# A change to a kernel

A Trainium2 kernel in raw Bass. Each change is traced through the code before it is run; then its result is given, and at the end why.

## The inputs

From the reference program:

~~~python
D_MODEL = 1024
BATCH = 1
SEQ = 2048
DEPTH = 1
N_MIXERS = 3
NORM_EPS = 1e-6
RW_HEAD = 64
RW_HEADS = D_MODEL // RW_HEAD
RW_WIDTH = RW_HEADS * RW_HEAD
RW_DECAY_RANK = 64
RW_AAA_RANK = 64
RW_VRES_RANK = 32
RW_GN_EPS = 64e-5
SSD_EXPAND = 2
SSD_WIDTH = SSD_EXPAND * D_MODEL
SSD_HEAD = 64
SSD_HEADS = SSD_WIDTH // SSD_HEAD
SSD_GROUPS = 8
SSD_STATE = 128
SSD_CONV = 4
SSD_CHUNK = 128
SSD_CONV_DIM = SSD_WIDTH + 2 * SSD_GROUPS * SSD_STATE
SB_HEAD = 64
SB_HEADS = D_MODEL // SB_HEAD
SB_WIDTH = SB_HEADS * SB_HEAD
SB_BLOCK = 128
SB_SCALE = 1.0 / math.sqrt(SB_HEAD)
MIX_WIDTH = D_MODEL
CONV_WIDTH = MIX_WIDTH // 2
ATTN_HEADS = 8
HEAD_DIM = (MIX_WIDTH - CONV_WIDTH) // ATTN_HEADS
ATTN_WIDTH = ATTN_HEADS * HEAD_DIM
CONV_K = 3
DILATED_CONFIGS = ((128, 1), (512, 4), (2048, 16))
Q_BLOCK = 128
NUM_BUCKETS = 32
MAX_DISTANCE = 1024
EPS = 1e-6
NEG = -1e30
_drawn_inputs = setup_inputs
def setup_inputs(seed=0):
    out = dict(first_inputs(seed))
    for name, value in second_inputs(seed + 1).items():
        if name != "x":
            out[name + "_2"] = value
    return out
def setup_inputs(seed=0):
    import zlib
    import numpy as np
    out = dict(_drawn_inputs(seed))
    spreads = {}
    factors = {'l0_w_up': 4.522,
     'l0_gn_b': 8.0,
     'conv_b_2': 8.0,
     'q_norm_w_2': 8.0,
     'k_norm_w_2': 8.0,
     'rel_bias_2': 3.568}
    for name, (base, spread) in spreads.items():
        noise = np.random.default_rng([zlib.crc32(name.encode()), seed]).standard_normal(out[name].shape)
        drawn = base * np.exp(spread * noise) if base else spread * noise
        out[name] = __import__('jax').numpy.asarray(drawn.astype(out[name].dtype))
    for name, factor in factors.items():
        out[name] = (out[name] * factor).astype(out[name].dtype)
    return out
~~~

## The kernel

This version passes the check below. Parts that the changes do not touch are left out, as marked.

~~~python
import math
from contextlib import ExitStack
import numpy as np
import concourse.bass as bass
from concourse import mybir
F32 = mybir.dt.float32
F16 = mybir.dt.float16
ALU = mybir.AluOpType
ACT = mybir.ActivationFunctionType
AX = mybir.AxisListType
ds = bass.ds
T = 2048
D = 1024
KT = D // 128
# ... lines 15 to 32 left out
def firm_wait(eng, sem, value, passed):
    eng.wait_ge(sem, value)
    eng.sem_inc(passed, 1)
class Place:
    def __init__(self, eng, sems, per, t, ahead=1, lag=0):
        self.eng, self.sems, self.per, self.t, self.ahead, self.sent = eng, sems, per, t, ahead, {}
        self.lag = lag
        self.firm = False
    def settle(self):
        self.firm = True
    def back(self, steps, name, k):
        per = self.per[name]
        value = self.t * per + ((self.ahead - steps - self.lag) * per + (per if k is None else k))
        if self.firm and not isinstance(value, int):
            firm_wait(self.eng, self.sems[name], value, self.sems["passed"])
        else:
            self.eng.wait_ge(self.sems[name], value)
    def need(self, name, k=None):
        self.back(0, name, k)
    def prev1(self, name, k=None):
        self.back(1, name, k)
    def prev(self, name, k=None):
        self.back(self.ahead, name, k)
    def did(self, ins, name, by=1):
        ins.then_inc(self.sems[name], by)
        self.firm = False
        self.sent[name] = self.sent.get(name, 0) + by
    def end(self):
        for n, k in self.sent.items():
            assert k == self.per[n], (n, k)
def norm_phase(nc, name, src, h, gain, ones):
    NB = T // 512
    with ExitStack() as c:
# ... lines 66 to 83 left out
        def _(act):
            for b in range(NB):
                for k in range(KT):
# ... lines 87 to 91 left out
                    act.activation(sq[n % 4][:], h[:, k, 512 * b:512 * b + 512], ACT.Square).then_inc(squared, 1)
            for b in range(NB):
                act.wait_ge(meaned, b + 1)
                act.activation(rstd[:, 512 * b:512 * b + 512], var[:, 512 * b:512 * b + 512],
                               ACT.Sqrt).then_inc(rooted, 1)
# ... lines 97 to 104 left out
        def _(dve):
            for b in range(NB):
                dve.wait_ge(summed, KT * (b + 1))
                dve.tensor_scalar(var[:, 512 * b:512 * b + 512], total[b][:], 1.0 / D, EPS,
                                  ALU.mult, ALU.add).then_inc(meaned, 1)
            for b in range(NB):
                col = slice(512 * b, 512 * b + 512)
                dve.wait_ge(rooted, b + 1)
                dve.reciprocal(var[:, col], rstd[:, col]).then_inc(inverted, 1)
# ... lines 114 to 117 left out
def rwkv_projections(nc, h, vec, w_in, w_up, a_up, proj):
    with ExitStack() as c:
        sems = Semaphores(nc, c)
        def sb(n, shape, dt=F32):
            return c.enter_context(nc.sbuf_tensor(f"pj_{n}", shape, dt))
# ... lines 123 to 155 left out
        def _(dve):
            for q in range(6):
                for hv in range(2):
                    if q > 0:
                        dve.wait_ge(s_mm, uses(q - 1, hv))
                    for k in range(KT):
# ... lines 162 to 164 left out
                        dve.scalar_tensor_tensor(xs[hv][:, k, :], diff[n % 2][:], vec[:, m:m + 1],
                                                 h[:, k, hv * HALF + 1:hv * HALF + HALF + 1],
                                                 ALU.mult, ALU.add).then_inc(s_xs, 1)
        @block.sync
        def _(sp):
            def load(i, n2):
                col = (n2 // KT) * D + ((n2 * 2 + i) % KT) * 128
                sp.dma_start(w[i][:], w_cols[:, :, ds(col, 128)]).then_inc(s_w[i], 16)
# ... lines 173 to 262 left out
CHUNK = 64
NCH = 128 // CHUNK
RW_HEADS = 16
RW_N = 64
DECAY = math.exp(-0.5)
# ... lines 268 to 271 left out
C_AT, _at = {}, 0
for _n, _w in C_WIDTHS.items():
    C_AT[_n] = _at
    _at += _w
C_TOTAL = _at
def shape_constants():
# ... lines 278 to 293 left out
    spread = np.concatenate([head == 2 * j + t // RW_N for j in range(KT)], 1)
# ... lines 295 to 297 left out
RW_PER = dict(
    in_r=16, in_k=16, in_v=16, in_g=16, in_sw=16, in_a=16,
    scan=1, exps=2, dec=1, kkr=1, ksq=1, ksum=1, kroot=1, kclamp=1, kinv=1, kspread=1, kk=1, am=1, kp=1, at=1, rt=1, b=1, bt=1, kt=1,
    rk=1, trans=8, tok=8, amat=16, amat_sb=16, lmat=4, lmat_sb=4, l_hi=4, l_lo=4, lt16=4,
# ... lines 302 to 306 left out
def rwkv_recurrence(nc, proj, yT, vec, consts):
    with ExitStack() as c:
        sems = Semaphores(nc, c)
        def sb(n, shape, dt=F32):
            return c.enter_context(nc.sbuf_tensor(f"rw_{n}", shape, dt))
        S = {n: sems.new(f"rw_{n}") for n in (*RW_PER, "passed")}
        s_init, s_const = sems.new("rw_init"), sems.new("rw_const")
        cst = sb("cst", [128, C_TOTAL])
        tile = [128, KT, 128]
        r_in, k_in, v_in, g_in, sw_in, a_in = (sb(n, tile) for n in ("r", "k", "v", "g", "sw", "a"))
        inputs = dict(r=r_in, k=k_in, v=v_in, g=g_in, sw=sw_in, a=a_in)
        csum = sb("csum", tile)
        pe1 = sb("pe1", [128, KT, NCH, CHUNK + 1])
        dec = sb("dec", [128, KT, NCH])
        pinv = sb("pinv", tile)
        kkr, tmp, am = (sb(n, tile) for n in ("kkr", "tmp", "am"))
        yraw, yn, ysq, bv = (sb(n, tile) for n in ("yraw", "yn", "ysq", "bv"))
        ar = sb("ar", [128, KT, 256])
        bt, kt, rk, ybuf = (sb(n, tile) for n in ("bt", "kt", "rk", "ybuf"))
        tok = [sb(f"tok{i}", tile) for i in range(4)]
        v_tok, b_tok, k_tok, a_tok = tok
        amat = sb("amat", [128, 2, KT, 512])
# ... lines 329 to 334 left out
        t1, u0, utok = (sb(n, [128, 2, KT, RW_N]) for n in ("t1", "u0", "utok"))
# ... lines 336 to 340 left out
        kinv, yinv = (sb(n, [32, 128]) for n in ("kinv", "yinv"))
        PS = c.enter_context(nc.psum_tensor("rw_ps", [128, 8, 512], F32))
        def bc(v):
            return vec[:, V[v]:V[v] + KT].unsqueeze(2).to_broadcast(tile)
# ... lines 345 to 350 left out
        def sel_t(j):
            at = C_AT["selectT"] + 128 * j
            return cst[0:32, at:at + 128]
        def four_of(a):
            return a.unsqueeze(1).to_broadcast(four)
        def rows(g):
            return slice(RW_N * g, RW_N * (g + 1))
        def bank(b, w=128):
            return PS[:, b, :].rearrange("p (j w) -> p j w", w=w)
        def two(b, w=128):
            return PS[:, b:b + 2, :].rearrange("p b (j w) -> p (b j) w", w=w)
# ... lines 362 to 365 left out
        def product(hf, l, g):
            return hf * 10 + (l - 1) * 2 + g + 1
        block = c.enter_context(nc.Block())
        p_view = proj.rearrange("q (j p) t -> q p j t", p=128)
# ... lines 370 to 403 stand in the diff
            run(sp, step)
            sp.wait_ge(S["stored"], 16 * (TILES + 1))
        @block.gpsimd
        def _(pool):
            pool.wait_ge(s_const, 16)
            pool.memset(pe1[:, :, :, 0:1], 1.0).then_inc(s_init, 1)
# ... lines 410 to 416 left out
            def split_l(f, hf):
                for g in range(2):
                    G = 2 * hf + g + 1
                    f.settle()
                    f.need("lmat_sb", G)
# ... lines 422 to 432 stand in the diff
                    f.did(pool.tensor_tensor(bt[:], kkr[:], a_in[:], ALU.mult), "b")
                    split_l(f, 0)
                    f.need("kp")
                    f.need("in_r")
                    f.prev("bonus")
                    f.did(pool.tensor_tensor(rk[:], r_in[:], am[:], ALU.mult), "rk")
                if b:
                    b.need("gsig")
                    b.did(pool.tensor_tensor(ybuf[:], g_in[:], ybuf[:], ALU.mult), "gs")
                    b.need("yn")
# ... lines 443 to 448 stand in the diff
        @block.scalar
        def _(act):
# ... lines 451 to 457 stand in the diff
                for l in range(6):
                    for g in range(2):
                        f.need("xy", level(hf, l, g))
                        act.copy(x16[g][:], bank(XB[g]))
                        f.did(act.copy(y16[g][:], bank(YB[g])), "xy_sb")
                    if hf == 0 and l == 1 and b:
                        b.need("yc")
                        b.did(act.activation(ysq[:], yn[:], ACT.Square), "ysq")
                    if hf == 0 and l == 3 and b:
                        std(b)
                    if hf == 1 and l == 0:
                        t1_copy(f, 0)
                    if hf == 1 and l == 1:
                        u0_copy(f, 0)
                    if hf == 1 and l == 2:
# ... lines 473 to 478 stand in the diff
            def std(b):
                b.need("var")
                b.prev("yspread")
                b.did(act.activation(yinv[:], PS[0:32, 6, 0:128], ACT.Sqrt, bias=gneps[:], scale=1.0 / RW_N), "ystd")
            def t1_copy(f, hf):
                f.need("t1", hf + 1)
                f.did(act.copy(t1[:, :, 4 * hf:4 * hf + 4, :], PS[:, 0, :].rearrange(heads_of, g=2, w=RW_N)), "t1_sb")
            def u0_copy(f, hf):
                f.need("u0", hf + 1)
                f.did(act.copy(u0[:, :, 4 * hf:4 * hf + 4, :], PS[:, 1, :].rearrange(heads_of, g=2, w=RW_N)), "u0_sb")
# ... lines 489 to 508 stand in the diff
                    b.prev("yc")
                    b.did(act.copy(yraw[:], two(4)), "y_sb")
                    b.need("m_sb")
                    b.did(act.copy(mst[0][:], mst[2][:]), "m_copy")
                if f:
                    for i in range(8):
                        f.need("trans", i + 1)
                        f.did(act.copy(tok[i // 2][:, 4 * (i % 2):4 * (i % 2) + 4, :], bank(TRB[i % 4])), "tok")
# ... lines 517 to 523 stand in the diff
                    std(b)
                if b:
                    b.need("in_g")
# ... lines 527 to 533 stand in the diff
        @block.vector
        def _(dve):
            dve.wait_ge(s_const, 16)
            dve.wait_ge(s_init, 5 + KT)
            split = "p j (c s) -> p j c s"
            def masked(f, n):
                f.need("amat", n + 1)
                f.did(dve.tensor_tensor(amat[:, n % 2, n // 2, :], PS[:, n % 2, :],
                                        cst[:, C_AT["maskA"]:C_AT["maskA"] + 512], ALU.mult), "amat_sb")
            def u_sum(b, ci):
                s = slice(CHUNK * ci, CHUNK * (ci + 1))
                b.need("u0_sb")
                b.need("u", ci + 1)
                b.did(dve.tensor_tensor(utok[s].rearrange("p g j v -> p g (j v)"), PS[s, 6:8, :],
                                        u0[s].rearrange("p g j v -> p g (j v)"), ALU.add), "u_sb")
            def m_next(b, ci):
                if ci == 0:
# ... lines 551 to 557 left out
                b.did(dve.tensor_tensor(mst[ci + 1][:], mtmp[:], dec[:, :, ci:ci + 1].to_broadcast([128, KT, RW_N]),
                                        ALU.mult), "m_sb")
            def centre(b):
# ... lines 561 to 563 left out
                b.did(dve.scalar_tensor_tensor(yn[:], two(6), -1.0 / RW_N, yraw[:], ALU.mult, ALU.add), "yc")
            def inverse_std(b):
                b.need("ystd")
                b.did(dve.reciprocal(yinv[:], yinv[:]), "yinv")
            def scale(b):
                b.need("yspread")
                b.did(dve.tensor_tensor(yn[:], yn[:], two(6), ALU.mult), "yn")
            def finish(b):
                b.need("yb")
                b.need("bv")
                b.did(dve.tensor_tensor(yn[:], yn[:], bv[:], ALU.add), "ysum")
# ... lines 575 to 581 stand in the diff
                    f.did(dve.tensor_tensor(lmat[g][:], bank(XB[g]), four_of(const("maskL")), ALU.mult), "lmat_sb")
                for l in range(1, 6):
                    for g in range(2):
                        f.need("w", product(hf, l, g))
                        f.did(dve.tensor_tensor(w16[g][:], bank(XB[g]), four_of(const("merge", l)), ALU.mult), "w_sb")
                    if hf == 0 and l == 1 and b:
                        centre(b)
                    if hf == 0 and l < 5:
                        masked(f, 8 + 2 * (l - 1))
                        masked(f, 9 + 2 * (l - 1))
                    if hf == 0 and l == 4 and b:
                        inverse_std(b)
                    if hf == 1 and l == 3 and b:
                        finish(b)
                    if hf == 1 and l == 4:
# ... lines 597 to 665 stand in the diff
        @block.tensor
        def _(pe):
            pe.wait_ge(s_const, 16)
            pe.wait_ge(s_init, 5 + KT)
            def sums_by_head(src):
                for j in range(KT):
                    last = pe.matmul(PS[0:32, 6, 0:128], sel(j), src[:, j, :], start=j == 0, stop=j == KT - 1)
                return last
            def spread(src, at):
                for j in range(KT):
                    last = pe.matmul(two(at)[:, j, :], sel_t(j), src[:], start=True, stop=True)
                return last
            def head_sums(src, at):
                for i in range(2):
                    last = pe.matmul(PS[:, at + i, :], const("headsum"),
                                     src[:, 4 * i:4 * i + 4, :].rearrange("p j s -> p (j s)"), start=True, stop=True)
                return last
            def a_matrices(f, n):
                jj, g = n // 2, n % 2
                R = rows(g)
                if n >= 2:
                    f.need("amat_sb", n - 1)
                pe.matmul(PS[:, g, 0:256], bt[R, jj, :], ar[R, jj, :], start=True, stop=True)
                f.did(pe.matmul(PS[:, g, 256:512], kt[R, jj, :], ar[R, jj, :], start=True, stop=True), "amat")
# ... lines 690 to 706 left out
            def w_tilde(f, hf):
                for g in range(2):
                    for jj in range(4):
                        j = 4 * hf + jj
                        last = pe.matmul(bank(0)[rows(g), jj, :], a_tok[:, j, rows(g)], xt32[:, g, j, :],
                                         start=True, stop=True)
                f.did(last, "wt")
            def u_state(b, ci):
                s = slice(CHUNK * ci, CHUNK * (ci + 1))
                b.settle()
                if ci == 0:
                    b.prev("m_copy")
                else:
                    b.need("m_sb", ci)
                for g in range(2):
                    for j in range(KT):
# ... lines 723 to 745 stand in the diff
                                             start=False, stop=True, skip_group_check=True)
                b.did(last, "y")
            def mean(b):
                b.need("y_sb")
                b.did(head_sums(yraw, 6), "mean")
            def variance(b):
                b.need("ysq")
                b.did(sums_by_head(ysq), "var")
# ... lines 754 to 759 stand in the diff
                    b.need("yn")
# ... lines 761 to 767 stand in the diff
                        last = pe.matmul(bank(XB[g])[:, jj, :], ar[R, 4 * hf + jj, 0:128], bt[R, 4 * hf + jj, :],
                                         start=True, stop=True)
                    f.did(last, "lmat")
                for l in range(6):
                    for g in range(2):
# ... lines 773 to 777 left out
                        for jj in range(4):
                            last = pe.matmul(bank(XB[g])[:, jj, :], lt16[g][:, jj, :], x16[g][:, jj, :],
# ... lines 780 to 783 left out
                    if hf == 0 and 1 <= l < 5:
                        a_matrices(f, 8 + 2 * (l - 1))
                        a_matrices(f, 9 + 2 * (l - 1))
                    if hf == 0 and l == 3 and b:
                        variance(b)
                    if hf == 0 and l == 5 and b:
                        spread_inverse_std(b)
                    if hf == 1 and l == 0:
                        f.need("amat_sb")
                        a_ak_v(f, 0)
                    if hf == 1 and l == 1:
                        u_zero(f, 0)
                    if hf == 1 and l == 2:
                        w_tilde(f, 0)
                    if hf == 1 and l == 3:
                        bonus(f, b)
# ... lines 800 to 805 stand in the diff
                            f.need("lmat_sb", 2 * hf + g + 1)
                            if hf == 1:
                                f.need("yt_sb", g + 1)
                        for jj in range(4):
                            W = w16[g][:, jj, :]
                            X, Y = (x16[g][:, jj, :], y16[g][:, jj, :]) if l else (ident16[:], ident16[:])
                            pe.matmul(bank(XB[g])[:, jj, :], Y, W, start=True, stop=False)
                            pe.matmul(bank(XB[g])[:, jj, :], ident16[:], X, start=False, stop=True)
                            pe.matmul(bank(YB[g])[:, jj, :], W, Y, start=True, stop=False)
                            last = pe.matmul(bank(YB[g])[:, jj, :], ident16[:], Y, start=False, stop=True)
                        f.did(last, "xy")
                for g in range(2):
                    f.need("xy_sb", level(hf, 5, g))
                    f.need("l_lo", 2 * hf + g + 1)
                    for jj in range(4):
                        Y = y16[g][:, jj, :]
                        pe.matmul(bank(XB[g])[:, jj, :], l_hi[g][:, jj, :], Y, start=True, stop=False)
                        pe.matmul(bank(XB[g])[:, jj, :], l_lo[g][:, jj, :], Y, start=False, stop=False)
                        pe.matmul(bank(XB[g])[:, jj, :], negid16[:], Y, start=False, stop=False)
                        last = pe.matmul(bank(XB[g])[:, jj, :], ident16[:], ident16[:], start=False, stop=True)
                    f.did(last, "e")
                for g in range(2):
                    f.need("e_sb", 2 * hf + g + 1)
                    for jj in range(4):
# ... lines 830 to 859 stand in the diff
                        if i >= 4:
                            f.need("tok", i - 3)
                        for jj in range(4):
                            last = pe.transpose(bank(TRB[i % 4])[:, jj, :], src[:, 4 * (i % 2) + jj, 0:128],
# ... lines 864 to 882 stand in the diff
    per = dict(w0=16, w1=16, res0=32, res1=32, out0=32, out1=32, mm=4, sum=4)
    with ExitStack() as c:
        sems = Semaphores(nc, c)
        def sb(n, shape, dt=F32):
            return c.enter_context(nc.sbuf_tensor(f"{name}_{n}", shape, dt))
        S = {n: sems.new(f"{name}_{n}") for n in per}
# ... lines 889 to 897 left out
        def part(dram, c2, i, hv):
            return dram[ds(c2 * 2 + i, 1), :, HALF * hv:HALF * hv + HALF].rearrange("j p t -> p (j t)")
        @block.sync
        def _(sp):
            for n in per:
                sp.sem_inc(S[n], per[n])
# ... lines 904 to 919 left out
        def _(act):
# ... lines 921 to 927 left out
            for hv in range(2):
                act.wait_ge(S[f"out{hv}"], 32 * (KT // 2 + 1))
# ... lines 930 to 963 left out
CW = D // 2
CB = CW // 128
HEADS = 8
DH = 64
def conv_branch(nc, h2, w_in, cvec, y2):
    order = (2, 0, 1, 3)
    per = dict(w0=32, w1=32, mm=8, gc=2, zu=2, tap0=1, tap1=1, tap2=1, gb=2, sig=2, sil=2, yc=1, out=16)
    with ExitStack() as c:
        sems = Semaphores(nc, c)
        def sb(n, shape, dt=F32):
            return c.enter_context(nc.sbuf_tensor(f"cv_{n}", shape, dt))
        S = {n: sems.new(f"cv_{n}") for n in (*per, "passed")}
# ... lines 976 to 986 left out
        READ = {0: ("gc", 0), 1: ("zu", 0), 2: ("gb", 0), 3: ("sil", 0)}
        @block.sync
        def _(sp):
            for n in per:
                sp.sem_inc(S[n], per[n])
# ... lines 992 to 1020 left out
        def _(act):
# ... lines 1022 to 1035 left out
            act.wait_ge(S["out"], 16 * (CB + 1))
# ... lines 1037 to 1069 left out
def attention_projections(nc, h2, w_in, qkv, gains, headsum, z_gate):
    per = dict(w0=16, w1=16, mm=4, sq=4, raw=4, ms=4, var=4, root=4, inv=4, norm=4)
    zper = dict(sig=4, out0=32, out1=32)
    with ExitStack() as c:
        sems = Semaphores(nc, c)
        def sb(n, shape, dt=F32):
            return c.enter_context(nc.sbuf_tensor(f"at_{n}", shape, dt))
        S = {n: sems.new(f"at_{n}") for n in (*per, *zper)}
# ... lines 1078 to 1099 left out
        def _(sp):
            for n in per:
                sp.sem_inc(S[n], per[n])
            for n in zper:
                sp.sem_inc(S[n], zper[n])
# ... lines 1105 to 1116 left out
            for hv in range(2):
                sp.wait_ge(S[f"out{hv}"], 32 * (PAIRS + 1))
# ... lines 1119 to 1161 left out
        def _(dve):
# ... lines 1163 to 1165 left out
            for kind, c2, at in pairs(dve):
                zat = Place(dve, S, zper, c2)
                for i in range(2):
                    for hv in range(2):
# ... lines 1170 to 1174 left out
                        if kind == 3:
                            dve.wait_ge(S["norm"], 4 * (2 * PAIRS + 1))
# ... lines 1177 to 1193 left out
            dve.wait_ge(S["norm"], 4 * (2 * PAIRS + 1))
# ... lines 1195 to 1200 left out
SKEW = 383
# ... lines 1202 to 1217 left out
def bias_tables(nc, rel_bias, onehot, skew, table):
    NG = len(DILATIONS)
    with ExitStack() as c:
# ... lines 1221 to 1224 left out
        flat = c.enter_context(nc.sbuf_tensor("bt_flat", [128, NG * HEADS, SKEW], F32))
        ps = [c.enter_context(nc.psum_tensor(f"bt_ps{i}", [128, 512], F32)) for i in range(2)]
        s_set, s_in, s_spread, s_mm, s_flat, s_skew, s_table = (
            sems.new(f"bt_{n}") for n in ("set", "in", "spread", "mm", "flat", "skew", "table"))
# ... lines 1229 to 1235 left out
        def _(sp):
# ... lines 1237 to 1239 left out
            for n in range(NG * HEADS):
                sp.wait_ge(s_flat, n + 1)
                sp.dma_start(skew[n].rearrange("(p x) -> p x", x=SKEW), flat[:, n, :]).then_inc(s_skew, 16)
# ... lines 1243 to 1256 left out
        def _(act):
            for n in range(NG * HEADS):
                act.wait_ge(s_mm, n + 1)
                act.copy(flat[:, n, :], ps[n % 2][:, 0:SKEW]).then_inc(s_flat, 1)
AT_PER = dict(stage=1, vtr=1, v_sb=1, s=4, s_red=4, neg=4, exps=4, ptr=4, p_sb=4, o=1, o_sb=1, out=16)
def window_attention(nc, qkv, table, ident, partial):
    with ExitStack() as c:
        sems = Semaphores(nc, c)
        def sb(n, shape, dt=F32):
            return c.enter_context(nc.sbuf_tensor(f"wa_{n}", shape, dt))
        S = {n: sems.new(f"wa_{n}") for n in (*AT_PER, "passed")}
        qs = [sb(f"qs{i}", [128, 4, QB]) for i in range(2)]
        ks, vs = ([sb(f"{n}{i}", [128, 4, 256]) for i in range(2)] for n in ("ks", "vs"))
        v_tok = [sb(f"v_tok{i}", [128, 2, CW]) for i in range(2)]
# ... lines 1271 to 1281 left out
        def steps(eng):
            def step(t, par, g, w, col, q0, k0):
                return Place(eng, S, AT_PER, t, AHEAD), par, g, w, col, q0, k0
# ... lines 1285 to 1311 left out
        def _(pe):
            for at, par, g, w, col, q0, k0 in steps(pe):
# ... lines 1314 to 1319 left out
                def scores(gi):
                    at.need("s_red", gi - 1) if gi >= 2 else at.prev1("s_red", gi + 3)
                    for jj, (j, m) in enumerate(group(gi)):
                        R = slice(DH * m, DH * m + DH)
# ... lines 1324 to 1334 left out
                def outputs(gi):
                    at.need("p_sb", gi + 1)
                    if gi == 0:
                        at.need("v_sb")
                        at.prev("o_sb")
                    for jj, (j, m) in enumerate(group(gi)):
                        for k, n in chunks(w):
                            h = 2 * j + m
                            last = pe.matmul(O_PS[par][:, h, :], pt[gi % 2][0:n, jj, k, :],
                                             v_tok[par][0:n, k, DH * h:DH * h + DH],
                                             start=k == 0, stop=k == len(chunks(w)) - 1)
                    return last
# ... lines 1347 to 1404 left out
        def _(sp):
            for n in AT_PER:
                sp.sem_inc(S[n], AHEAD * AT_PER[n])
# ... lines 1408 to 1412 left out
            sp.wait_ge(S["out"], 16 * (48 + AHEAD))
MG_PER = dict(top=1, top2=1, low=1, e=1, ed=1, s1=1, s2=1, inv=1, wg=1, prod=1, o1=1, o2=1, tr=1, gated=1)
def merge_attention(nc, partial, z_gate, y2_dram, y2, ident):
    NG = len(DILATIONS)
    with ExitStack() as c:
        sems = Semaphores(nc, c)
        def sb(n, shape, dt=F32):
            return c.enter_context(nc.sbuf_tensor(f"mg_{n}", shape, dt))
        S = {n: sems.new(f"mg_{n}") for n in (*MG_PER, "passed")}
# ... lines 1422 to 1438 left out
        def spread(a, g=NG):
            return a.unsqueeze(1).to_broadcast([128, g, HEADS])
        @block.sync
        def _(sp):
            for n in MG_PER:
                sp.sem_inc(S[n], AHEAD * MG_PER[n])
# ... lines 1445 to 1505 left out
def build(nc, xT, vecs, consts, w_in, w_up, a_up, w_out, w_in2, cvec, gains, rel_bias, onehot, w_out2, outT,
          dbg=None):
    NG = len(DILATIONS)
# ... lines 1509 to 1584 left out
~~~

## The check

Each version is built for the chip and then run in the instruction-level simulator with its race detector on. The run must end, and the outputs must be finite and agree with the reference within bounds. A version can fail by a data race, a semaphore race, a deadlock, NaN or inf, wrong values, a read of memory that it has not written, or a refusal by the build. The simulator fills memory that was never written with NaN and refuses most reads of bytes that still belong to an earlier tile.

## Change 1, to the kernel above

~~~diff
--- before.py
+++ after.py
@@ -370,34 +370,42 @@
         y_view = yT.rearrange("(j p) t -> p j t", p=128)
         TILES = T // 128
         def run(eng, step):
-            step(Place(eng, S, RW_PER, 0), None)
-            with eng.Fori(1, TILES) as t:
-                f, b = Place(eng, S, RW_PER, t), Place(eng, S, RW_PER, t, lag=1)
-                step(f, b)
-                for place in (f, b):
-                    place.end()
-                assert not set(f.sent) & set(b.sent)
-            step(None, Place(eng, S, RW_PER, TILES - 1))
+            def place(t, lag=0):
+                return Place(eng, S, RW_PER, t, lag=lag)
+            step(place(0), None, None)
+            step(place(1), place(0), None)
+            with eng.Fori(1, TILES - 1) as t:
+                n, f, b = place(t, -1), place(t), place(t, 1)
+                step(n, f, b)
+                sent = {}
+                for at in (n, f, b):
+                    for name, k in at.sent.items():
+                        sent[name] = sent.get(name, 0) + k
+                assert all(RW_PER[name] == k for name, k in sent.items()), sent
+            step(None, place(TILES - 1), place(TILES - 2))
+            step(None, None, place(TILES - 1))
+        def tokens(at):
+            return ds(at.t * 128 - 128 * at.lag, 128)
         @block.sync
         def _(sp):
             def load(f, name, q, freed):
                 f.settle()
-                for n in freed:
-                    f.prev(n)
-                at = f.t * 128
-                f.did(sp.dma_start(inputs[name][:], p_view[q, :, :, ds(at, 128)]), f"in_{name}", 16)
-            def step(f, b):
+                for reader in freed:
+                    f.prev(reader)
+                f.did(sp.dma_start(inputs[name][:], p_view[q, :, :, tokens(f)]), f"in_{name}", 16)
+            def step(n, f, b):
                 if f:
-                    load(f, "sw", 4, ["scan"])
-                    load(f, "k", 1, ["kkr", "kp"])
-                    load(f, "a", 5, ["am", "b"])
                     load(f, "r", 0, ["rt", "rk"])
                     load(f, "v", 2, ["bv", "trans"])
+                if n:
+                    load(n, "k", 1, ["kkr", "kp"])
+                    load(n, "sw", 4, ["scan"])
+                    load(n, "a", 5, ["am", "b"])
+                if f:
                     load(f, "g", 3, ["gs"])
                 if b:
                     b.need("yout")
-                    at = (b.t - b.lag) * 128 if isinstance(b.t, int) else b.t * 128 - 128 * b.lag
-                    b.did(sp.dma_start(y_view[:, :, ds(at, 128)], ybuf[:]), "stored", 16)
+                    b.did(sp.dma_start(y_view[:, :, tokens(b)], ybuf[:]), "stored", 16)
             sp.dma_start(cst[:], consts).then_inc(s_const, 16)
             for n in RW_PER:
                 sp.sem_inc(S[n], RW_PER[n])
@@ -422,11 +430,8 @@
                     f.did(pool.tensor_copy(l_hi[g][:], lmat[g][:]), "l_hi")
                     f.need("l_hi", G)
                     f.did(pool.tensor_tensor(l_lo[g][:], lmat[g][:], l_hi[g][:], ALU.subtract), "l_lo")
-            def step(f, b):
+            def step(n, f, b):
                 if f:
-                    f.need("in_k")
-                    f.prev("at")
-                    f.did(pool.tensor_tensor(kkr[:], k_in[:], bc("k_k"), ALU.mult), "kkr")
                     f.need("kk")
                     f.need("in_a")
                     f.prev("lmat")
@@ -443,6 +448,11 @@
                     b.did(pool.tensor_tensor(yn[:], yn[:], bc("gn_w"), ALU.mult), "yw")
                     b.need("yw")
                     b.did(pool.tensor_tensor(yn[:], yn[:], bc("gn_b"), ALU.add), "yb")
+                if n:
+                    n.need("in_k")
+                    n.prev("at")
+                    n.prev("b")
+                    n.did(pool.tensor_tensor(kkr[:], k_in[:], bc("k_k"), ALU.mult), "kkr")
                 if f:
                     split_l(f, 1)
             run(pool, step)
@@ -451,7 +461,25 @@
             act.wait_ge(s_const, 16)
             act.wait_ge(s_init, 5 + KT)
             heads_of = "p (g j w) -> p g j w"
-            def inverse(f, b, hf):
+            def decays(n, i):
+                flat = csum[:].rearrange("p j (c s) -> p j c s", s=CHUNK)
+                if i == 0:
+                    n.need("scan")
+                    n.prev("at")
+                    n.prev("rt")
+                    n.prev("bt")
+                    n.prev("dec")
+                    n.did(act.activation(pe1[:, :, :, 1:CHUNK + 1], flat, ACT.Exp, scale=-DECAY), "exps")
+                else:
+                    n.did(act.activation(pinv[:], csum[:], ACT.Exp, scale=DECAY), "exps")
+            def key_squares(n):
+                n.need("kkr")
+                n.did(act.activation(tmp[:], kkr[:], ACT.Square), "ksq")
+            def key_root(n):
+                n.need("ksum")
+                n.prev("kspread")
+                n.did(act.activation(kinv[:], PS[0:32, 6, 0:128], ACT.Sqrt), "kroot")
+            def inverse(n, f, b, hf):
                 for g in range(2):
                     f.need("amat_sb", 8 * hf + 8)
                     f.did(act.copy(lt16[g][:], amat[:, g, 4 * hf:4 * hf + 4, 0:128]), "lt16")
@@ -473,6 +501,15 @@
                         wt_copy(f, 0)
                     if hf == 1 and l == 4:
                         t1_copy(f, 1)
+                    if hf == 1 and n:
+                        if l == 1:
+                            key_squares(n)
+                        if l == 3:
+                            decays(n, 0)
+                        if l == 4:
+                            decays(n, 1)
+                        if l == 5:
+                            key_root(n)
                 for g in range(2):
                     f.need("yt", 2 * hf + g + 1)
                     f.did(act.copy(xt32[:, g, 4 * hf:4 * hf + 4, :], bank(YB[g])), "yt_sb")
@@ -489,20 +526,12 @@
             def wt_copy(f, hf):
                 f.need("wt", hf + 1)
                 f.did(act.copy(wt[:, 4 * hf:4 * hf + 4, :], bank(0)), "wt_sb")
-            def step(f, b):
-                if f:
-                    f.need("scan")
-                    f.prev("at")
-                    f.prev("bt")
-                    f.prev("dec")
-                    flat = csum[:].rearrange("p j (c s) -> p j c s", s=CHUNK)
-                    f.did(act.activation(pe1[:, :, :, 1:CHUNK + 1], flat, ACT.Exp, scale=-DECAY), "exps")
-                    f.did(act.activation(pinv[:], csum[:], ACT.Exp, scale=DECAY), "exps")
-                    f.need("kkr")
-                    f.did(act.activation(tmp[:], kkr[:], ACT.Square), "ksq")
-                    f.need("ksum")
-                    f.prev("kspread")
-                    f.did(act.activation(kinv[:], PS[0:32, 6, 0:128], ACT.Sqrt), "kroot")
+            def step(n, f, b):
+                if n and not f:
+                    decays(n, 0)
+                    decays(n, 1)
+                    key_squares(n)
+                    key_root(n)
                 if b:
                     b.need("y")
                     b.prev("mean")
@@ -517,7 +546,7 @@
                     f.need("exps")
                     f.prev("m_sb")
                     f.did(act.copy(dec[:], pe1[:, :, :, CHUNK]), "dec")
-                    inverse(f, b, 0)
+                    inverse(n, f, b, 0)
                 elif b:
                     b.need("yc")
                     b.did(act.activation(ysq[:], yn[:], ACT.Square), "ysq")
@@ -527,7 +556,7 @@
                     b.prev("stored")
                     b.did(act.activation(ybuf[:], g_in[:], ACT.Sigmoid), "gsig")
                 if f:
-                    inverse(f, b, 1)
+                    inverse(n, f, b, 1)
                     u0_copy(f, 1)
                     wt_copy(f, 1)
             run(act, step)
@@ -575,7 +604,32 @@
                 b.need("ysum")
                 b.need("gs")
                 b.did(dve.tensor_tensor(ybuf[:], yn[:], ybuf[:], ALU.mult), "yout")
-            def inverse(f, b, hf):
+            def decay_sums(n):
+                n.need("in_sw")
+                n.prev("exps")
+                at = C_AT["restart"]
+                n.did(dve.tensor_tensor_scan(csum[:].rearrange("p j s -> p (j s)"), cst[:, at:at + 1024],
+                                             sw_in[:].rearrange("p j s -> p (j s)"), 0.0, ALU.mult, ALU.add),
+                      "scan")
+            def key_factor(n):
+                n.need("in_a")
+                n.prev("kt")
+                n.prev("rk")
+                n.did(dve.scalar_tensor_tensor(am[:], a_in[:], -1.0, bc("k_a"), ALU.add, ALU.mult), "am")
+            def keys(n):
+                n.need("am")
+                n.need("in_k")
+                n.did(dve.scalar_tensor_tensor(am[:], am[:], 1.0, k_in[:], ALU.add, ALU.mult), "kp")
+            def inverse_norm(n):
+                n.need("kroot")
+                n.did(dve.tensor_scalar(kinv[:], kinv[:], 1e-12, None, ALU.max), "kclamp")
+                n.need("kclamp")
+                n.did(dve.reciprocal(kinv[:], kinv[:]), "kinv")
+                n.need("exps")
+                n.need("kp")
+                n.prev("amat")
+                n.did(dve.tensor_tensor(kt[:], am[:], pinv[:], ALU.mult), "kt")
+            def inverse(n, f, b, hf):
                 for g in range(2):
                     f.need("lmat", 2 * hf + g + 1)
                     f.did(dve.tensor_tensor(w16[g][:], bank(XB[g]), four_of(const("merge")), ALU.mult), "w_sb")
@@ -597,69 +651,61 @@
                         f.need("bonus")
                         f.prev("ysum")
                         f.did(dve.tensor_tensor(bv[:], two(6), v_in[:], ALU.mult), "bv")
+                    if hf == 1 and n:
+                        if l == 1:
+                            decay_sums(n)
+                        if l == 2:
+                            key_factor(n)
+                        if l == 5:
+                            keys(n)
                 for g in range(2):
                     f.need("e", 2 * hf + g + 1)
                     f.did(dve.tensor_copy(w16[g][:], bank(XB[g])), "e_sb")
-            def step(f, b):
+            def step(n, f, b):
+                if n and not f:
+                    decay_sums(n)
+                    key_factor(n)
+                    keys(n)
+                    inverse_norm(n)
                 if f:
-                    f.need("in_sw")
-                    f.prev("exps")
-                    at = C_AT["restart"]
-                    f.did(dve.tensor_tensor_scan(csum[:].rearrange("p j s -> p (j s)"), cst[:, at:at + 1024],
-                                                 sw_in[:].rearrange("p j s -> p (j s)"), 0.0, ALU.mult, ALU.add),
-                          "scan")
-                    f.need("in_a")
-                    f.prev("kt")
-                    f.prev("rk")
-                    f.did(dve.scalar_tensor_tensor(am[:], a_in[:], -1.0, bc("k_a"), ALU.add, ALU.mult), "am")
-                    f.need("am")
-                    f.need("in_k")
-                    f.did(dve.scalar_tensor_tensor(am[:], am[:], 1.0, k_in[:], ALU.add, ALU.mult), "kp")
-                    f.need("kroot")
-                    f.prev("kspread")
-                    f.did(dve.tensor_scalar(kinv[:], kinv[:], 1e-12, None, ALU.max), "kclamp")
-                    f.need("kclamp")
-                    f.did(dve.reciprocal(kinv[:], kinv[:]), "kinv")
+                    f.need("kspread")
+                    f.did(dve.tensor_tensor(kkr[:], kkr[:], two(2), ALU.mult), "kk")
                 if b:
                     b.prev("y")
                     u_sum(b, 0)
-                if f:
-                    f.need("kspread")
-                    f.did(dve.tensor_tensor(kkr[:], kkr[:], two(0), ALU.mult), "kk")
-                if b:
                     m_next(b, 0)
                 if f:
+                    f.need("b")
                     f.need("exps")
-                    f.need("kp")
                     f.prev("lmat")
-                    f.did(dve.tensor_tensor(kt[:], am[:], pinv[:], ALU.mult), "kt")
+                    f.did(dve.tensor_tensor(bt[:], bt[:], pinv[:], ALU.mult), "bt")
                 if b:
                     u_sum(b, 1)
                 if f:
-                    f.need("b")
-                    f.did(dve.tensor_tensor(bt[:], bt[:], pinv[:], ALU.mult), "bt")
+                    f.need("kk")
+                    f.did(dve.scalar_tensor_tensor(ar[:, :, 0:128].rearrange(split, s=CHUNK),
+                                                   kkr[:].rearrange(split, s=CHUNK), -1.0, pe1[:, :, :, 0:CHUNK],
+                                                   ALU.mult, ALU.mult), "at")
                 if b:
                     m_next(b, 1)
                 if f:
-                    f.need("kk")
                     f.need("in_r")
                     f.prev("y")
-                    f.did(dve.scalar_tensor_tensor(ar[:, :, 0:128].rearrange(split, s=CHUNK),
-                                                   kkr[:].rearrange(split, s=CHUNK), -1.0, pe1[:, :, :, 0:CHUNK],
-                                                   ALU.mult, ALU.mult), "at")
                     f.did(dve.tensor_tensor(ar[:, :, 128:256].rearrange(split, s=CHUNK),
                                             r_in[:].rearrange(split, s=CHUNK), pe1[:, :, :, 1:CHUNK + 1],
                                             ALU.mult), "rt")
-                    for n in range(8):
-                        masked(f, n)
-                    inverse(f, b, 0)
+                    for i in range(8):
+                        masked(f, i)
+                    inverse(n, f, b, 0)
                 elif b:
                     centre(b)
                     inverse_std(b)
                 if b:
                     scale(b)
                 if f:
-                    inverse(f, b, 1)
+                    inverse(n, f, b, 1)
+                    if n:
+                        inverse_norm(n)
                 elif b:
                     finish(b)
             run(dve, step)
@@ -723,23 +769,33 @@
                         last = pe.matmul(PS[s, 6 + g, RW_N * j:RW_N * (j + 1)], wt[rows(g), j, s],
                                          mst[ci][rows(g), j, :], start=True, stop=True)
                 b.did(last, "u")
-            def m_state(b, ci):
+            def m_from_v(ci):
+                s = slice(CHUNK * ci, CHUNK * (ci + 1))
+                for g in range(2):
+                    for j in range(KT):
+                        pe.matmul(bank(2 + ci, RW_N)[rows(g), j, :], k_tok[s, j, rows(g)], v_tok[s, j, rows(g)],
+                                  start=j == 0, stop=True, skip_group_check=True)
+            def m_from_u(b, ci):
                 s = slice(CHUNK * ci, CHUNK * (ci + 1))
                 b.settle()
                 b.need("u_sb", ci + 1)
                 for g in range(2):
                     for j in range(KT):
-                        o = bank(2 + ci, RW_N)[rows(g), j, :]
-                        pe.matmul(o, k_tok[s, j, rows(g)], v_tok[s, j, rows(g)], start=True, stop=False)
-                        last = pe.matmul(o, b_tok[s, j, rows(g)], utok[s, g, j, :], start=False, stop=True)
+                        last = pe.matmul(bank(2 + ci, RW_N)[rows(g), j, :], b_tok[s, j, rows(g)], utok[s, g, j, :],
+                                         start=False, stop=True, skip_group_check=True)
                 b.did(last, "m")
-            def outputs(b):
+            def y_from_v():
+                for g in range(2):
+                    for j in range(KT):
+                        pe.matmul(two(4)[rows(g), j, :], v_tok[:, j, rows(g)], amat[:, g, j, 384:512],
+                                  start=j % 4 == 0, stop=True, skip_group_check=True)
+            def y_from_u(b):
                 for g in range(2):
                     R = rows(g)
                     for j in range(KT):
                         o = two(4)[R, j, :]
-                        pe.matmul(o, utok[:, g, j, :], amat[:, g, j, 128:256], start=True, stop=False)
-                        pe.matmul(o, v_tok[:, j, R], amat[:, g, j, 384:512], start=False, stop=True)
+                        pe.matmul(o, utok[:, g, j, :], amat[:, g, j, 128:256], start=False, stop=True,
+                                  skip_group_check=True)
                         for ci in range(NCH):
                             s = slice(CHUNK * ci, CHUNK * (ci + 1))
                             last = pe.matmul(o[:, s], mst[ci][R, j, :], ar[R, j, 128 + CHUNK * ci:192 + CHUNK * ci],
@@ -754,6 +810,13 @@
             def spread_inverse_std(b):
                 b.need("yinv")
                 b.did(spread(yinv, 6), "yspread")
+            def key_sums(n):
+                n.need("ksq")
+                n.prev("bv")
+                n.did(sums_by_head(tmp), "ksum")
+            def key_spread(n):
+                n.need("kinv")
+                n.did(spread(kinv, 2), "kspread")
             def bonus(f, b):
                 f.need("rk")
                 if b:
@@ -761,7 +824,7 @@
                 for j in range(KT):
                     last = pe.matmul(two(6)[:, j, :], rkbd[:, j, :], rk[:, j, :], start=True, stop=True)
                 f.did(last, "bonus")
-            def inverse(f, b, hf):
+            def inverse(n, f, b, hf):
                 for g in range(2):
                     R = rows(g)
                     for jj in range(4):
@@ -800,6 +863,8 @@
                     if hf == 1 and l == 4:
                         f.need("wt_sb", 1)
                         a_ak_v(f, 1)
+                    if hf == 1 and l == 5 and n:
+                        key_sums(n)
                     for g in range(2):
                         f.need("w_sb", level(hf, l, g))
                         if l == 0:
@@ -830,30 +895,29 @@
                         pe.matmul(bank(YB[g])[:, jj, :], x16[g][:, jj, :], w16[g][:, jj, :], start=True, stop=False)
                         last = pe.matmul(bank(YB[g])[:, jj, :], ident16[:], y16[g][:, jj, :], start=False, stop=True)
                     f.did(last, "yt")
-            def step(f, b):
-                if f:
-                    f.need("ksq")
-                    f.prev("bv")
-                    f.did(sums_by_head(tmp), "ksum")
+            def step(n, f, b):
+                if n and not f:
+                    key_sums(n)
+                    key_spread(n)
                 if b:
                     b.need("wt_sb")
                     b.need("u0_sb")
                     b.need("yt_sb")
                     b.need("bv")
+                    if f:
+                        f.need("kroot")
+                    u_state(b, 0)
+                    if f:
+                        f.settle()
+                        f.need("kk")
+                    m_from_v(0)
+                    m_from_u(b, 0)
+                    m_from_v(1)
+                    u_state(b, 1)
+                    y_from_v()
+                    m_from_u(b, 1)
+                    y_from_u(b)
                 if f:
-                    f.need("kroot")
-                for ci in range(NCH):
-                    if b:
-                        u_state(b, ci)
-                    if f and ci == 0:
-                        f.need("kinv")
-                        f.did(spread(kinv, 0), "kspread")
-                    if b:
-                        m_state(b, ci)
-                if b:
-                    outputs(b)
-                if f:
-                    f.need("kk")
                     for i, (src, made) in enumerate((s, m) for s, m in ((v_in, "in_v"), (bt, "bt"), (kt, "kt"),
                                                                         (ar, "at")) for _ in range(2)):
                         f.need(made)
@@ -864,19 +928,22 @@
                                                 const("ident"))
                         f.did(last, "trans")
                     f.need("rt")
+                    f.need("tok", 6)
+                    for i in range(8):
+                        a_matrices(f, i)
                     f.need("tok")
-                    for n in range(8):
-                        a_matrices(f, n)
                     f.prev("m_add")
                     f.prev("y_sb")
-                    inverse(f, b, 0)
+                    inverse(n, f, b, 0)
                 elif b:
                     mean(b)
                     variance(b)
                     spread_inverse_std(b)
                 if f:
-                    inverse(f, b, 1)
+                    inverse(n, f, b, 1)
                     u_zero(f, 1)
+                    if n:
+                        key_spread(n)
                     w_tilde(f, 1)
             run(pe, step)
 def output_projection(nc, name, src, y, w_out, residual, dst):
~~~

### Trace

1. Hunks in order.
 - `run`: two-stage (f, b) becomes three-stage (n = t+1, f = t, b = t-1). Two head steps, `Fori(1, TILES - 1)`, two tail steps.
 - sync: loads reordered; k, sw, a move to n. `tokens` replaces the address arithmetic.
 - gpsimd: `kkr` moves to n, after `yb`, with an added `prev("b")`.
 - scalar: `decays`, `key_squares`, `key_root` for n go inside `inverse` hf=1, with an added `prev("rt")`.
 - vector: scan, am, kp, kclamp, kinv, kt go to n. kk reads `two(2)`, bt moves ahead of `u_sum(b, 1)` and at ahead of `m_next(b, 1)`.
 - tensor: ksum goes to hf=1 l=5. kspread goes to banks 2-3 after `u_zero(f, 1)`. m and y split into v part and u part. `a_matrices` runs after `tok` 6.

2. Semaphore arithmetic. Each semaphore starts at `per`. `need` gives t·per + (1 - lag)·per + per, that is per·(tile+2). For n with lag -1 and t=1 (tile 2) with per=1 the value is 4: one initial plus tiles 0, 1, 2. `prev` gives 3. Tiles as n: 0, 1, then 2..15 in the loop, none in the tail. As f: 0, 1..14, 15. As b: 0..13, 14, 15. Each occurs once. In the loop, exps sums to 2 from n and every other moved name to its `per`, so the assert holds. `tokens` for n is t·128 + 128, correct.

3. Start-up. Step 0: SP loads k0, sw0, a0. Pool kkr; DVE scan, am, kp; ACT exps, ksq; PE ksum; ACT kroot; DVE kclamp, kinv, kt; PE kspread. All `prev` values equal the initial `per`. Each wait names an earlier link of that chain, so it ends. Step 1 (n=1, f=0): kk needs kspread(0), present.

4. Could SP block the middle trip? Order: r(t), v(t), k(t+1), sw(t+1), a(t+1), g(t), store(t-1). The a load waits for b(t), which pool does first in step t from kk(t) and in_a(t), the latter loaded in step t-1. g(t) waits for gs(t-1), which needs gsig, before hf=1 on ACT. The store waits for yout(t-1), at hf=1 l=3 on DVE. DVE before that needs in_sw and in_a of t+1, both queued ahead of the store. No cycle.

5. Could ACT, pool, PE and DVE wait in a ring inside hf=1? ACT at l=1 waits for kkr(n); pool reaches it after yb, whose yn comes from `scale(b)` before DVE's hf=1. Pool's later `split_l(f, 1)` is needed by PE only before e. PE's key_sums at l=5 needs ksq (ACT l=1) and `n.prev("bv")`, which is bv(t), issued by DVE at l=4. ACT key_root follows xy of l=5. DVE inverse_norm comes after its own hf=1 loop. PE's key_spread then gets kinv, and w_tilde follows. Acyclic.

6. Moved SBUF writes.
 - pe1 and pinv: written at l=3 and 4 after at, rt, bt, dec of tile t; kt(t) precedes bt(t), and the bt wait covers both pinv readers as DVE's queue is strict FIFO.
 - csum: scan waits both exps.
 - am: `prev("kt")`, `prev("rk")`.
 - kt: its readers are the transposes and a_matrices; `n.prev("amat")` asks for all 16 of tile t, after the transposes, and matmuls complete in program order.
 - kkr: `prev("at")` and `prev("b")` close both readers.
 - tmp: ksq(t+1) overwrites what ksum(t) read, but ACT waited for ksum(t) in `key_root`.
 - kinv: the dropped `prev("kspread")` on DVE is carried by kroot, which has it.

7. Is at, now ahead of `prev("y")`, writing under a reader? It writes `ar[:, :, 0:128]`; y reads from 128 up, and rt, which writes that half, still follows `f.prev("y")`. Readers of 0:128 end with lmat, waited for before bt on the same queue. `need("kk")` and `need("exps")` precede at. The DVE same-queue dependences (am to kp, kclamp to kinv, kp to kt, b to bt) have explicit waits, which matters because the Trainium skill's page on VectorE says DRAIN does not make a read-after-write safe.

8. Bank 6. key_sums(n) follows bv(t), the last reader of banks 6-7. ACT reads it in kroot(n). The next writer, `u_state(b, 0)` of the next step, stands behind `f.need("kroot")`, f now being that tile. In step 1 no b exists, but PE waited for kinv(0) before kspread(0), hence kroot(0).

9. Banks 2-3. XB, YB assignments are left out; the `prev("m_add")` and `prev("y_sb")` ahead of inverse suggest banks 2-5. Before key_spread PE has waited e_sb for both g. If banks 2-3 include a YB bank, the yt_sb wait matters; u_zero, whose lines are left out, stands between. kk then reads banks 2-3 and m_from_v(0) stands behind `f.need("kk")`. In step 1 PE reaches inverse only after transposes that need bt, thus b, thus kk. Nothing printed breaks this.

10. Accumulation bits. m_from_v writes eight j of one bank with `start=j == 0`; the clear covers the whole bank on the quadrants of rows(g), so j=1..7 overwrite and set bits, and g=1 touches other quadrants. The Trainium skill's PSUM page states just this idiom. m_from_u then adds. y: `two(4)` has four j per bank and `start=j % 4 == 0` clears each bank once per g; the utok and mst products add. No other start hits banks 2-5 in between; u_state(b, 1) writes 6-7.

11. Order of the recurrence. m_from_u(0) waits u_sb 1; u_state(1) waits m_sb 1; DVE does u_sum 0, m_next 0, bt, u_sum 1, at, m_next 1. m_from_u(1) waits u_sb 2. DVE's rt waits for y, which needs no later DVE result. Writes to bank 3 run beside the DVE read of bank 2, different banks. y_from_v writes banks 4-5 after yt_sb and earlier y_sb waits.

12. a_matrices after `need("tok", 6)`: copies 6 and 7 may still read TRB[2] and TRB[3] while banks 0-1 are written. TRB is left out. The transposes come before the m_add and y_sb waits, so TRB lies in 0, 1, 6, 7; the change is safe if 0 and 1 come first. The full `need("tok")` still precedes mean and inverse.

13. Forecast. No printed line gives a fault. The riskiest new access is kspread in banks 2-3 across the step boundary, closed by `f.need("kk")` ahead of m_from_v(0). Residual doubt is the unseen TRB order, which would show as a PSUM race. A pass is expected.

Verdict before the run: it passes the check (chance of passing: 82 in 100).

### Result

The version passed the check.

## Why change 1 passed

A near version failed with a data race:

~~~text
PsumBankConflict: PSUM bank conflict (core 0): PE WRITE(rw_ps) and the earlier Activation READ(rw_ps) both use PSUM bank 6, partitions 0-31, and nothing orders them: the earlier instruction is Activation instruction #320 and engine PE is only synchronized with Activation instructions through #319.
Prior Instruction I-1997 : ACT TensorCopy wait:S[rw_trans]>=R[Activation_tmp_1994] out=[dt.float32@rw_tok3_set:[[1024, 128], [1, 512]]] in=[dt.float32@rw_ps_set+3072:[[4096, 128], [1, 512]]]  update:S[rw_tok]++1
[cut]
~~~

From that version to this one:

~~~diff
--- before.py
+++ after.py
@@ -853,5 +853,4 @@
                         spread_inverse_std(b)
                     if hf == 1 and l == 0:
-                        f.need("tok")
                         f.need("amat_sb")
                         a_ak_v(f, 0)
@@ -910,4 +909,5 @@
                     u_state(b, 0)
                     if f:
+                        f.settle()
                         f.need("kk")
                     m_from_v(0)
@@ -932,4 +932,5 @@
                     for i in range(8):
                         a_matrices(f, i)
+                    f.need("tok")
                     f.prev("m_add")
                     f.prev("y_sb")
~~~

The easiest place to break is PE's shortened wait before `a_matrices`. `f.need("tok", 6)` covers six of the eight ACT copies that empty the transpose banks. Copies i = 6 and 7 may still be reading `bank(TRB[2])` and `bank(TRB[3])`.

The near version's message fixes the bank. Its ACT read writes the first half of `rw_tok3`, so it is copy i = 6, and it starts at element 3072 = 6·512, so `TRB[2]` is bank 6. PE was synchronized through #319 and the read is #320, which fits a wait that ends at copy i = 5.

In the near version the full `f.need("tok")` stood at `hf == 1 and l == 0`, after the hf = 0 inverse. The waits on `m_add` and `y_sb` do not cover the copy: m_add's position is unseen, but on ACT the `y_sb` copy comes before the `tok` copies. The message does not name the PE write. It is likely `mean`, whose `head_sums(yraw, 6)` starts at bank 6, though its call site is left out.

Here `f.need("tok")` stands directly after `a_matrices`, so all eight copies end before the inverse writes. The deciding rule, that two engines on one bank and quadrant need an order, comes from the message; the Trainium skill's PSUM page says the same.

On a chip. No chip run of this version is shown, and a pass in the simulator leaves that open.

The trace in hindsight. The forecast was right. Step 12 decided it: it named copies 6 and 7, their transpose banks and the full `tok` wait. It inferred "TRB lies in 0, 1, 6, 7"; the message confirms bank 6 for `TRB[2]`, and the other entries remain unprinted. That the wait "still precedes mean" also rests on a call site left out.

Step 6 is false in one place: "`prev("at")` and `prev("b")` close both readers". `kkr` has four printed readers: ksq, kk, at and b. The other two are closed through at, which waits for kk, which waits for kspread, which depends on ksum and so on ksq.

Step 7 has a false item too: it lists b to bt among the DVE same-queue dependences, but `b` is written by `pool.tensor_tensor` on gpsimd, so that wait is across engines; it is present all the same.

Step 9 rested on the unseen XB, YB and `u_zero`; the pass settles that doubt for the simulator only.

To carry over. When a wait for all PSUM copies is cut to a partial count, list the banks that the remaining copies still read, and check that the full wait, or a count that covers the copies of that bank, stands before the next write to any of them.
